# A change to a kernel

A Trainium2 kernel in raw Bass. Each change is traced through the code before it is run; then its result is given, and at the end why.

## The inputs

From the reference program:

~~~python
D_MODEL = 1024
BATCH = 1
SEQ = 128
DEPTH = 2
DEC_BATCH = 1
DEC_SEQ = 256
PAST_LEN = 128
GRID_W = 64
N_BRANCH = 4
BRANCH_W = D_MODEL // 4
POOL_GROUPS = 4
POOL_GC = BRANCH_W // POOL_GROUPS
POOL_WINDOWS = (2, 4, 8, 16)
DA_HEADS = 4
DA_HD = BRANCH_W // DA_HEADS
DA_D = DA_HD // 2
FT_GROUPS = 4
FT_GC = BRANCH_W // FT_GROUPS
MLA_HEADS = 4
MLA_NOPE = 64
MLA_ROPE = 32
MLA_V = 64
MLA_QK = MLA_NOPE + MLA_ROPE
Q_LORA = 192
KV_LORA = 128
FFN_HIDDEN = 2816
CONV_W = 3
ROPE_BASE = 10000.0
EPS = 1e-6
Q_BLOCK = 128
GATE_COLS = N_BRANCH * D_MODEL
POOL_COLS = BRANCH_W
DA_COLS = 3 * DA_HEADS * DA_HD
FT_COLS = BRANCH_W
MLA_COLS = Q_LORA + KV_LORA + MLA_ROPE
IN_COLS = GATE_COLS + POOL_COLS + DA_COLS + FT_COLS + MLA_COLS
IN_SPLITS = [GATE_COLS, GATE_COLS + POOL_COLS, GATE_COLS + POOL_COLS + DA_COLS,
             GATE_COLS + POOL_COLS + DA_COLS + FT_COLS]
kernel_name = 'hybrid_diffusion_prefix_trunk_step'
~~~

The reference program's inputs, by name, type and shape:

~~~text
x_prompt: float32 [1, 128, 1024]
x_sample: float32 [1, 256, 1024]
c: float32 [1, 1024]
c_ctx: float32 [1024]
cache_diff_k: float32 [1, 2, 128, 4, 64]
cache_diff_v: float32 [1, 2, 128, 4, 64]
cache_mla_ckv: float32 [1, 2, 128, 128]
cache_mla_krope: float32 [1, 2, 128, 32]
w_ada: float32 [2, 1024, 6144]
b_ada: float32 [2, 6144]
g_norm1: float32 [2, 1024]
g_norm2: float32 [2, 1024]
w_in: float32 [2, 1024, 5728]
pool_w: float32 [2, 4, 64, 64]
pool_scale: float32 [2, 256]
diff_qnorm: float32 [2, 32]
diff_knorm: float32 [2, 32]
diff_lambda: float32 [2, 4, 32]
diff_subln: float32 [2, 64]
mla_qa_norm: float32 [2, 192]
w_uq: float32 [2, 192, 384]
mla_kv_norm: float32 [2, 128]
w_ukv: float32 [2, 128, 512]
mla_qnorm: float32 [2, 96]
mla_knorm: float32 [2, 96]
w_branch: float32 [2, 4, 256, 1024]
w_out: float32 [2, 1024, 1024]
w_up: float32 [2, 1024, 5632]
conv_w: float32 [2, 3, 5632]
conv_b: float32 [2, 5632]
w_down: float32 [2, 2816, 1024]
~~~

## The kernel

This version passes the check below. Parts that the changes do not touch are left out, as marked.

~~~python
import math
from contextlib import ExitStack
import concourse.bass as bass
from concourse import mybir
F32 = mybir.dt.float32
F32R = mybir.dt.float32r
ACT = mybir.ActivationFunctionType
ALU = mybir.AluOpType
AX = mybir.AxisListType.X
P = 128
D = 1024
KD = D // P
DEPTH = 2
CTX, LAT, PAST = 128, 256, 128
GAP = 2
L0 = CTX + GAP
TOK = CTX + GAP + LAT
GRID_W = 64
HEADS = 4
HD = 64
DAD = 32
QKW = 96
NOPE, ROPE, VW = 64, 32, 64
QL, KVL = 192, 128
FFN = 2816
FB = FFN // P
EPS = 1e-6
WINDOWS = (2, 4, 8, 16)
UNIT = KD * P
SLOTS = 4
U_MIX, U_GATE, U_BR, U_OUT, U_UP, U_DN = 13, 32, 8, 8, 2 * FB, 3 * KD
G0 = U_MIX
B0 = G0 + U_GATE
O0 = B0 + U_BR
P0 = O0 + U_OUT
D0 = P0 + U_UP
UNITS = D0 + U_DN
SLOT_USES = [len(range(s, UNITS, SLOTS)) for s in range(SLOTS)]
ADA = 48
HEAD, ADA_M, ADA_S, ADA_E = 16, 32, 40, 48
HEAD_PARTS = ((0, 4), (4, 8), (8, 12), (12, 14), (14, 16))
ADA_STEP = [1, 1, 2] * 4 + [0] + [1] * 11
ADA_TAIL = 1
STRIP = 32
PREP_GATES = 8
ROPE_STEPS = (2, 4, 6, 8)
STEPS = 24
MIX = ["xa0", "xa1", "q0", "q1", "k0", "k1", "v0", "v1", "xc0", "xc1", "cq", "ckv", "cqr"]
PJ = {n: i for i, n in enumerate(("xa0", "xa1", "xc0", "xc1", "q0", "q1", "k0", "k1", "cq", "ckv", "cqr"))}
SPLIT_ORDER = (0, 1, 4, 5, 2, 3, 6, 7)
HEAD_PARAMS = 8 + 8 + ADA
PCOL, _n = {}, 0
for _name, _w in (("g1", 8), ("g2", 8), ("b_ada", ADA), ("conv_w", 3 * 2 * FB), ("conv_b", 2 * FB),
                  ("pool_scale", 2), ("qn", 1), ("kn", 1), ("subln", 1), ("one_minus_init", 1),
                  ("lam_init", 1), ("lam", 4 * DAD), ("qa_a", 1), ("qa_b", 1), ("kvn", 1),
                  ("mqn", 1), ("mkn", 1), ("w_uq_a", HEADS * QKW), ("w_uq_b", HEADS * QKW),
                  ("w_ukv", HEADS * (NOPE + VW)), ("pool_w", 2 * P)):
    PCOL[_name] = (_n, _n + _w)
    _n += _w
PW = _n
CCOL = {n: (i * P, (i + 1) * P) for i, n in enumerate(("ones", "ident", "ones32", "ones64", "rot"))}
CCOL["dft"] = (5 * P, 7 * P)
CCOL["cos"] = (7 * P, 9 * P)
CCOL["sin"] = (9 * P, 11 * P)
CW = 11 * P
TP_C, TP_L = 0, 4 * CTX
TF_C = TP_L + 4 * 2 * LAT
TF_L = TF_C + 2 * CTX
TW = TF_L + 2 * 2 * LAT
HC = 2 * PAST + HEADS * HD + PAST + PAST
ACT_OWN, DVE_OWN = 19, 178
class Links:
    def __init__(self, eng, sem, per_layer):
        self.eng, self.sem, self.per, self.n = eng, sem, per_layer, 0
        self.layer = 0
    def __call__(self, ins):
        self.n += 1
        return ins.then_inc(self.sem, 1)
    def wait(self, but=0):
        self.eng.wait_ge(self.sem, self.layer * self.per + self.n - but)
def program(nc, stream, ada_w, params, caches, consts, time_consts, x_in, cond,
            y_out, k_out, v_out, ckv_out, krope_out):
    ctx = ExitStack()
    with ctx:
        def tile(name, width, offset, dt=F32, parts=P):
            offset = -(-offset // 32) * 32
            return nc.alloc_sbuf_tensor_at(name, [parts, width], dt, offset=offset), offset + 4 * width
        def sem(name):
            return ctx.enter_context(nc.semaphore(name))
        def blocks(t, width=TOK):
            return t[:, :].rearrange("p (k t) -> p k t", t=width)
# ... lines 92 to 111 left out
        mod_t, o = tile("mod", ADA * 2, o)
# ... lines 113 to 129 left out
        br_t, o = tile("branch", 8 * TOK, o)
# ... lines 131 to 139 left out
        rt_t, rt_end = tile("rope_tmp", 2 * LAT, nc.sbuf_usable_end - 4 * 2 * LAT - 32)
# ... lines 141 to 144 left out
        mlo_t, o = tile("merged_lo", KD * TOK, o, F32R)
# ... lines 146 to 157 left out
        brl, brh = blocks(brl_t), blocks(brh_t)
        ghi, glo = blocks(ghi_t), blocks(glo_t)
        qm, km, kmp = blocks(qm_t), blocks(km_t), blocks(kmp_t, PAST)
        val, vm = blocks(val_t, HEADS * HD), blocks(vm_t, HEADS * VW)
        conds = blocks(conds_t, STRIP)
        condx = lamp_t[:, 0:2 * KD].rearrange("p (k c) -> p k c", c=2)
        heada, headb = blocks(heada_t, UNIT), blocks(headb_t, UNIT)
        head = [heada[:, a] for a in range(8)] + [headb[:, a] for a in range(6)] + [ada[0][:, :], ada[1][:, :]]
        mod, sc1, sc2 = blocks(mod_t, 2), blocks(sc1_t, 2), blocks(sc2_t, 2)
        gated = wide_t[:, :].rearrange("p (a n t) -> p a n t", a=2, n=4)
        msum = blocks(ms_t)
        branch_hi = [brh[:, SPLIT_ORDER.index(b)] if b < 6 else ahi[:, b] for b in range(8)]
        branch_bank = [[bank_of % 7 for bank_of in range(4 * d, 4 * d + 4)] for d in range(KD)]
        ftmp = ft_t[:, :].rearrange("p (a n t) -> p a n t", a=2, n=4)
        gates = [blocks(gate_a)[:, g] if g < PREP_GATES else blocks(gate_b)[:, g - PREP_GATES]
                 for g in range(U_GATE)]
        rs = blocks(rs_t, TOK + PAST)
        exps = wide_t[:, 4 * TOK:4 * TOK + 4 * 384].rearrange("p (a m k) -> p a m k", a=2, m=2)
        pts = (pt_t[:, :], pj_t[:, PJ["cq"] * TOK:PJ["cq"] * TOK + 3 * P])
        pt = [t.rearrange("p (k q) -> p k q", q=P) for t in pts]
        rsn = rs_t[:, 0:TOK]
        zz, fa = blocks(z_t, 2 * P), blocks(fa_t, 4 * P)
        wb = [(whi[s][:, :].rearrange("p (k m) -> p k m", m=P), wlo[s][:, :].rearrange("p (k m) -> p k m", m=P))
              for s in range(SLOTS)]
        wv = [(whi[s][:, :].rearrange("p (k m) -> p k m", m=2 * P), wlo[s][:, :].rearrange("p (k m) -> p k m", m=2 * P))
              for s in range(SLOTS)]
        small = sm[:, :]
        EPSC, NEGLAM, GSUB = small[:, 0:1], small[:, 1:2], small[:, 2:3]
        def pc(name, a=0, b=None, p0=0, p1=P):
            lo, hi = PCOL[name]
            return par[p0:p1, lo + a:(hi if b is None else lo + b)]
        def cc(name, p0=0, p1=P, a=0, b=None):
            lo, hi = CCOL[name]
            return cn[p0:p1, lo + a:(hi if b is None else lo + b)]
        bank = [ctx.enter_context(nc.psum_tensor(f"bank{i}", [P, 512], F32)) for i in range(8)]
        RANGES = ((0, CTX, 0), (L0, TOK, 1))
        TILES = (0, L0, L0 + P)
# ... lines 195 to 202 left out
        hi_ready, lo_ready, unit_done, ada_done = sem("hi_ready"), sem("lo_ready"), sem("unit_done"), sem("ada_done")
        act_own, dve_own, pool_own = sem("act_own"), sem("dve_own"), sem("pool_own")
        cond_exp, cond_ready, eps_ready, br_gap = sem("cond_exp"), sem("cond_ready"), sem("eps_ready"), sem("branch_gap")
        sq_ready, ss_done, rstd_ready, norm_full, norm_hi, norm_lo = (
            sem(n) for n in ("sq_ready", "ss_done", "rstd_ready", "norm_full", "norm_hi", "norm_lo"))
        mod_read = sem("mod_read")
# ... lines 209 to 218 left out
        scores_done, nm_ready, exp_done, probs_ready, turned, turned_out, av_done, av_out = (
            sem(n) for n in ("scores_done", "negmax_ready", "exp_done", "probs_ready", "turned", "turned_out",
                             "av_done", "av_out"))
        subsq, subss, subrs, sub_out = sem("sub_sq"), sem("sub_ss"), sem("sub_rstd"), sem("sub_out")
        br_hi, br_lo = sem("branch_hi"), sem("branch_lo")
        br_done, gated_ready, merged_ready, mrg_hi, mrg_lo = (
            sem(n) for n in ("branch_done", "gated_ready", "merged_ready", "merged_hi", "merged_lo"))
        x1_ready, x2_ready = sem("x1_ready"), sem("x2_ready")
        tap1, conv_g, conv_v, mlp_tanh, mlp_full, mlp_hi, mlp_lo = (
            sem(n) for n in ("tap1", "conv_gate", "conv_val", "mlp_tanh", "mlp_full", "mlp_hi", "mlp_lo"))
        FROM = 1
        block = ctx.enter_context(nc.Block())
        @block.sync
        def _(sp):
            def load_head(a, at):
                part = next(n for n, (a0, a1) in enumerate(HEAD_PARTS) if a0 <= a < a1)
                sp.dma_start(head[a], ada_w[at, :, :].rearrange("a p n -> (a p) n")).then_inc(head_loaded[part], 16)
# ... lines 236 to 241 left out
            for l in range(DEPTH):
                def load_ada(a):
                    sp.wait_ge(ada_done, l * ADA + a - 1)
                    row = l * (ADA - HEAD) + DEPTH * HEAD + a - HEAD
                    sp.dma_start(ada[a % 2][:, :], ada_w[row:row + 1, :, :].rearrange("a p n -> (a p) n")
                                 ).then_inc(ada_loaded[a % 2], 16)
                def load_unit(u, i=0):
                    sp.wait_ge(unit_done, FROM + l * UNITS + i * SLOTS + max(u - SLOTS + 1, 0))
                    row = l * UNITS + i * SLOTS + u
                    sp.dma_start(raw[u % SLOTS][:, :],
                                 stream[row:row + 1, :, :].rearrange("a p n -> (a p) n")
                                 ).then_inc(raw_loaded[u % SLOTS], 16)
                def load_params(c0, c1, done):
                    sp.dma_start(par[:, c0:c1], params[l:l + 1, :, c0:c1].rearrange("a p n -> (a p) n")).then_inc(done, 16)
                sp.wait_ge(x2_ready, FROM + l * KD)
                load_params(0, HEAD_PARAMS, head_par_loaded)
# ... lines 258 to 298 left out
            for k0, k1 in ((0, 6), (6, 7), (7, 8)):
                sp.wait_ge(x2_ready, FROM + (DEPTH - 1) * KD + k1)
                sp.dma_start(y_out[:, k0 * TOK:k1 * TOK], x_t[:, k0 * TOK:k1 * TOK]).then_inc(y_stored, 16)
            sp.wait_ge(y_stored, 48)
            sp.wait_ge(stored, 16 * 4 * DEPTH)
        @block.gpsimd
        def _(pool):
            nc.gpsimd.memset(small[:, 0:1], EPS).then_inc(eps_ready, 1)
            own = Links(pool, pool_own, KD * 2)
            for l in range(DEPTH):
                own.layer = l
                own.n = 0
                pool.wait_ge(da_normed, l * 4 + 4)
                pool.dma_start(k_out[l:l + 1, :, :].rearrange("a p n -> (a p) n").rearrange("p (b t) -> p b t", t=CTX),
                               pj[:, PJ["k0"]:PJ["k1"] + 1, 0:CTX]).then_inc(stored, 16)
                pool.dma_start(v_out[l:l + 1, :, :].rearrange("a p n -> (a p) n"), val[:, 0, :]).then_inc(stored, 16)
                pool.dma_start(krope_out[l:l + 1, :, :].rearrange("a p n -> (a p) n"),
                               pj[NOPE:QKW, PJ["cqr"], 0:CTX]).then_inc(stored, 16)
                pool.wait_ge(ckv_normed, l + 1)
                pool.dma_start(ckv_out[l:l + 1, :, :].rearrange("a p n -> (a p) n"),
                               pj[:, PJ["ckv"], 0:CTX]).then_inc(stored, 16)
                pool.wait_ge(stored, l * 64 + 64)
                for d in range(KD):
                    s = d % 2
                    pool.wait_ge(gated_ready, FROM + (l * KD + d + 1) * 4)
                    if d >= 2:
                        pool.wait_ge(mrg_lo, l * KD + d - 1)
                    own(nc.gpsimd.tensor_tensor(gated[:, s, 0, :], gated[:, s, 0, :], gated[:, s, 1, :], ALU.add))
                    own(nc.gpsimd.tensor_tensor(gated[:, s, 2, :], gated[:, s, 2, :], gated[:, s, 3, :], ALU.add))
                    own.wait()
                    nc.gpsimd.tensor_tensor(msum[:, s, :], gated[:, s, 0, :], gated[:, s, 2, :], ALU.add).then_inc(merged_ready, 1)
        @block.scalar
        def _(act):
            def A(out, in_, func, **kw):
                return nc.scalar.activation(out, in_, func, **kw)
            def logs():
                nc.scalar.preload_act_table_set("natural_log_exp_and_others")
            def tanhs():
                nc.scalar.preload_act_table_set("exp_and_others")
# ... lines 338 to 341 left out
            def square(k):
                A(wide[:, k:k + 2, :], x[:, k:k + 2, :], ACT.Square).then_inc(sq_ready, 1)
# ... lines 344 to 347 left out
            for l in range(DEPTH):
                own.layer = l
                own.n = 0
                def split(u, i=0):
                    s = u % SLOTS
                    act.wait_ge(raw_loaded[s], 16 * (l * SLOT_USES[s] + i + u // SLOTS + 1))
                    act.wait_ge(unit_done, FROM + l * UNITS + i * SLOTS + max(u - SLOTS + 1, 0))
                    A(whi[s][:, :], raw[s][:, :], ACT.Copy).then_inc(hi_ready, 1)
                def rstds(items, after={}):
                    for i in range(len(items) + 1):
                        if i < len(items):
                            out, ss, width, ready, (semaphore, count) = items[i]
                            act.wait_ge(semaphore, count)
                            own(A(out, ss, ACT.Ln, scale=1.0 / width, bias=EPSC[0:out.shape[0]]))
                        if i >= 1:
                            out, ready = items[i - 1][0], items[i - 1][3]
                            own.wait(1 if i < len(items) else 0)
                            A(out, out, ACT.Exp, scale=-0.5).then_inc(ready, 1)
                        if i in after:
                            after[i]()
                def norm(n):
                    shift = mod[:, 0:8, :] if n == 0 else mod[:, 24:32, :]
                    act.wait_ge(ss_done, l * 2 + n + 1)
                    own(A(rsn, bank[4][:, 0:TOK], ACT.Ln, scale=1.0 / D, bias=EPSC))
                    own.wait()
                    A(rsn, rsn, ACT.Exp, scale=-0.5).then_inc(rstd_ready, 1)
                    if n == 0:
                        split(0)
                        split(1)
                    else:
                        tanhs()
                        split(P0 + 2)
                    for k in range(KD):
                        act.wait_ge(norm_full, (l * 2 + n) * KD + k + 1)
                        for a, e, c in RANGES:
                            ins = A(ahi[:, k, a:e], wide[:, k, a:e], ACT.Identity, bias=shift[:, k, c:c + 1])
                        ins.then_inc(norm_hi, 1)
# ... lines 385 to 388 left out
                for u in range(U_MIX):
                    split(u + 2)
                    act.wait_ge(unit_done, FROM + l * UNITS + u + 1)
                    name = MIX[u]
                    if name in PJ:
# ... lines 394 to 402 left out
                def gate(g):
                    u = G0 + g
                    act.wait_ge(unit_done, FROM + l * UNITS + u + 1)
                    if g < PREP_GATES:
                        A(gates[g], bank[u % 2][:, 0:TOK], ACT.Copy).then_inc(gate_ready, 1)
                    else:
                        A(gates[g], bank[u % 2][:, 0:TOK], ACT.Tanh, scale=0.5).then_inc(gate_ready, 1)
# ... lines 410 to 466 left out
                def turn_out(i):
                    act.wait_ge(turned, l * STEPS + i + 1)
                    act.wait_ge(av_done, FROM + l * STEPS // 2 + i // 2)
                    n = P if (i // 4) % 3 == 0 else 3 * P
                    A(pts[i % 2][:, 0:n], bank[4][:, 0:n], ACT.Copy).then_inc(turned_out, 1)
                def split_branch(n):
                    b = SPLIT_ORDER[n]
                    A(branch_hi[b], br[:, b, :], ACT.Copy).then_inc(br_hi, 1)
# ... lines 475 to 513 left out
                for d in range(KD + 1):
                    if d < KD:
                        split(B0 + d + 2)
                    if d >= 1:
                        act.wait_ge(merged_ready, l * KD + d)
                        A(mhi[:, d - 1, :], msum[:, (d - 1) % 2, :], ACT.Copy, scale=0.5).then_inc(mrg_hi, 1)
                for d in range(KD):
                    split(O0 + d + 2)
                    if d in (3, 5, 7):
                        act.wait_ge(x1_ready, FROM + l * KD + d - 1)
                        square(d - 3)
                logs()
                act.wait_ge(x1_ready, FROM + l * KD + KD)
                square(KD - 2)
                norm(1)
                for i in range(FB // 2):
                    for j in range(2):
# ... lines 531 to 533 left out
                        split(u + 3, i)
                        act.wait_ge(unit_done, FROM + l * UNITS + i * SLOTS + u + 2)
                        act.wait_ge(mlp_lo, FROM + l * FB + i * 2 + j)
                        for m in range(2):
# ... lines 538 to 556 left out
        def _(dve):
            V = nc.vector
            setup = sem("setup")
            V.memset(conds_t[:, :], 0.0).then_inc(setup, 1)
            dve.wait_ge(cond_exp, 1)
            V.tensor_scalar(condx, condx, 1.0, None, ALU.add).then_inc(setup, 1)
            dve.wait_ge(setup, 2)
            V.reciprocal(condx, condx).then_inc(setup, 1)
            dve.wait_ge(setup, 3)
            V.tensor_tensor(conds[:, :, 0:2], condx, cond_t[:, :].rearrange("p (k c) -> p k c", c=2), ALU.mult).then_inc(cond_ready, 1)
            for s in (unit_done, x1_ready, x2_ready, av_done, av_out, turned_out, mla_roped, da_roped, gated_ready,
                      mod_read):
# ... lines 569 to 572 left out
            own = Links(dve, dve_own, DVE_OWN)
            for l in range(DEPTH):
                own.layer = l
                own.n = 0
                def split(u, i=0):
                    s = u % SLOTS
                    dve.wait_ge(hi_ready, l * UNITS + i * SLOTS + u + 1)
                    V.tensor_tensor(wlo[s][:, :], raw[s][:, :], whi[s][:, :].bitcast(F32), ALU.subtract).then_inc(lo_ready, 1)
                def low(out, full, high):
                    return V.tensor_tensor(out, full, high.bitcast(F32), ALU.subtract)
                def modulation(g, k0, k1, c0=0):
                    w = (k1 - k0) * STRIP
                    dve.wait_ge(ada_done, l * ADA + (HEAD, ADA_M, ADA_S, ADA_E)[g])
                    own.wait()
                    V.transpose(rt_t[:, 0:w], bank[7][:, c0:c0 + w]).then_inc(mod_read, 1)
                    dve.wait_ge(mod_read, FROM + 4 * l + g + 1)
                    own(V.tensor_tensor(mod[:, k0:k1, :], turned_mod[:, 0:k1 - k0, 0:2],
                                        pc("b_ada", k0, k1).unsqueeze(2).to_broadcast([P, k1 - k0, 2]), ALU.add))
                def scales(out, k0, gain):
                    own.wait()
                    own(V.scalar_tensor_tensor(out, mod[:, k0:k0 + KD, :], 1.0,
                                               pc(gain).unsqueeze(2).to_broadcast([P, KD, 2]), ALU.add, ALU.mult))
                def norm(n):
                    scale, shift = (sc1, mod[:, 0:8, :]) if n == 0 else (sc2, mod[:, 24:32, :])
                    if n == 0:
                        split(0)
                        split(1)
                        dve.wait_ge(head_par_loaded, 16 * l + 16)
                        modulation(0, 0, 16)
                        scales(sc1, 8, "g1")
                    for t in (ahi, alo):
                        own(V.memset(t[:, :, CTX:L0].bitcast(F32), 0.0))
                    own.wait()
                    dve.wait_ge(rstd_ready, l * 2 + n + 1)
                    for k in range(KD + 1):
                        if k < KD:
                            for a, b, c in RANGES:
                                ins = V.scalar_tensor_tensor(wide[:, k, a:b], x[:, k, a:b], scale[:, k, c:c + 1],
                                                             rsn[:, a:b], ALU.mult, ALU.mult)
                            ins.then_inc(norm_full, 1)
                        if k >= 1:
                            dve.wait_ge(norm_hi, (l * 2 + n) * KD + k)
                            for a, b, c in RANGES:
                                ins = V.scalar_tensor_tensor(alo[:, k - 1, a:b], wide[:, k - 1, a:b], shift[:, k - 1, c:c + 1],
                                                             ahi[:, k - 1, a:b].bitcast(F32), ALU.add, ALU.subtract)
                            ins.then_inc(norm_lo, 1)
                norm(0)
                V.memset(br[:, :, CTX:L0], 0.0).then_inc(br_gap, 1)
# ... lines 621 to 623 left out
                own(V.tensor_tensor(lp, lam[:, :, 0, :], lam[:, :, 1, :], ALU.mult))
                own.wait()
                V.reduce_sum(small[:, 4:6], lp, AX).then_inc(lam_prod, 1)
                dve.wait_ge(lam_exp, l + 1)
                own(V.tensor_tensor(small[:, 1:2], small[:, 7:8], small[:, 6:7], ALU.subtract))
                own.wait()
                own(V.tensor_tensor(NEGLAM, NEGLAM, pc("lam_init"), ALU.subtract))
                own(V.tensor_tensor(GSUB, pc("subln"), pc("one_minus_init"), ALU.mult))
                for u in range(U_MIX):
                    split(u + 2)
                for i, (name, gain) in enumerate((("q0", "qn"), ("q1", "qn"), ("k0", "kn"), ("k1", "kn"))):
                    dve.wait_ge(prs, l * 6 + i + 1)
                    r = pj[:, PJ[name], :]
                    V.scalar_tensor_tensor(r, r, pc(gain), rs_t[:, i * TOK:(i + 1) * TOK], ALU.mult, ALU.mult).then_inc(da_normed, 1)
                dve.wait_ge(prs, l * 6 + 5)
                r = pj[:, PJ["cq"], :]
# ... lines 640 to 642 left out
                dve.wait_ge(prs, l * 6 + 6)
                own.wait()
                r = pj[:, PJ["ckv"], :]
                V.scalar_tensor_tensor(r, r, pc("kvn"), z_t[:, 0:TOK], ALU.mult, ALU.mult).then_inc(ckv_normed, 1)
                split(G0 + 2)
                split(G0 + 3)
                for i, (n0, n1) in enumerate((("q0", "q1"), ("k0", "k1"))):
# ... lines 650 to 656 left out
                    own(V.tensor_tensor(xs, xs, cc("cos").unsqueeze(1).to_broadcast([P, 2, LAT]), ALU.mult))
                    own.wait()
                    V.tensor_tensor(xs, xs, tmp, ALU.add).then_inc(da_roped, 1)
                split(G0 + 4)
# ... lines 661 to 681 left out
                V.scalar_tensor_tensor(kmp_t[0:QKW, :], kmp_t[0:QKW, :], pc("mkn", p1=QKW),
                                       rs_t[0:QKW, 4 * TOK:4 * TOK + 512], ALU.mult, ALU.mult).then_inc(uk_normed, 1)
                split(G0 + 7)
                split(G0 + 8)
                split(G0 + 9)
                def attention_out(i):
                    n, c0 = (2 if i < 12 else 6), TILES[(i // 4) % 3]
                    dve.wait_ge(av_done, FROM + (l * STEPS + i + 1) // 2)
                    V.tensor_copy(br[:, n:n + 2, c0:c0 + P],
                                  bank[5][:, 0:2 * P].rearrange("p (b t) -> p b t", b=2)).then_inc(av_out, 1)
                def rope(i):
                    t, h = (qm, km)[i // 2], 2 * (i % 2)
# ... lines 694 to 702 left out
                    own(V.tensor_tensor(xs, xs, cc("cos", NOPE, QKW).unsqueeze(1).to_broadcast([ROPE, 2, LAT]), ALU.mult))
                    own.wait()
                    V.tensor_tensor(xs, xs, tmp, ALU.add).then_inc(mla_roped, 1)
                def low_branch(n):
                    b = SPLIT_ORDER[n]
                    dve.wait_ge(br_hi, l * 8 + n + 1)
                    low(brl[:, b, :], br[:, b, :], branch_hi[b]).then_inc(br_lo, 1)
                for i in range(STEPS):
# ... lines 711 to 715 left out
                    mx, nm, su, ri = (small[:, c + 2 * q:c + 2 * q + maps] for q in range(4))
                    dve.wait_ge(scores_done, l * STEPS + i + 1)
                    for m in range(maps):
                        own(V.reduce_max(small[:, c + m:c + m + 1], bank[2 + m][:, 0:n], AX))
                    own.wait()
                    V.tensor_scalar(nm, mx, -scale, None, ALU.mult).then_inc(nm_ready, 1)
                    dve.wait_ge(exp_done, l * STEPS + i + 1)
                    own(V.reciprocal(ri, su))
                    own.wait()
                    a0 = exps[:, i % 2, 0, 0:n]
                    if maps == 2:
                        own(V.tensor_tensor(ri[:, 1:2], ri[:, 1:2], NEGLAM, ALU.mult))
                        own(V.tensor_scalar(a0, a0, ri[:, 0:1], None, ALU.mult))
                        own.wait()
                        V.scalar_tensor_tensor(a0, exps[:, i % 2, 1, 0:n], ri[:, 1:2], a0, ALU.mult, ALU.add).then_inc(probs_ready, 1)
                    else:
                        V.tensor_scalar(a0, a0, ri[:, 0:1], None, ALU.mult).then_inc(probs_ready, 1)
                    if i == 15:
                        dve.wait_ge(av_out, FROM + l * 6 + 3)
                        for b in range(2):
                            dve.wait_ge(subrs, l * 2 + b + 1)
                            r = br[:, 2 + b, :]
                            V.scalar_tensor_tensor(r, r, GSUB, wide[:, 2 + b, :], ALU.mult, ALU.mult).then_inc(sub_out, 1)
                    if i >= 1 and (i - 1) % 4 == 3:
                        attention_out(i - 1)
                    if i == 12:
                        modulation(1, 16, 32)
                    if 3 <= i < 7:
                        low_branch(i - 3)
                    if i in ROPE_STEPS:
                        rope(ROPE_STEPS.index(i))
                    if i in (18, 19):
                        low_branch(i - 14)
                attention_out(STEPS - 1)
                modulation(2, 32, 40)
                scales(sc2, 32, "g2")
                low_branch(6)
                low_branch(7)
                def merged_low(d):
                    dve.wait_ge(mrg_hi, l * KD + d + 1)
                    V.scalar_tensor_tensor(mlo[:, d, :], msum[:, d % 2, :], 0.5, mhi[:, d, :].bitcast(F32),
                                           ALU.mult, ALU.subtract).then_inc(mrg_lo, 1)
                for d in range(KD):
                    for n in range(4):
                        if n < 3:
                            dve.wait_ge(br_done, (l * KD + d) * 3 + n + 1)
                        else:
                            dve.wait_ge(unit_done, FROM + l * UNITS + B0 + d + 1)
                        if d >= 2:
                            dve.wait_ge(merged_ready, l * KD + d - 1)
                        V.scalar_tensor_tensor(gated[:, d % 2, n, :], gates[n * KD + d], 1.0,
                                               bank[branch_bank[d][n]][:, 0:TOK],
                                               ALU.add, ALU.mult).then_inc(gated_ready, 1)
                    split(B0 + d + 2)
                    if d >= 1:
                        merged_low(d - 1)
                merged_low(KD - 1)
                def residual(d, b, gate0, done):
                    for a, e, c in RANGES:
                        ins = V.scalar_tensor_tensor(x[:, d, a:e], bank[b][:, a:e], mod[:, gate0 + d, c:c + 1], x[:, d, a:e],
                                                     ALU.mult, ALU.add)
                    ins.then_inc(done, 1)
                for d in range(KD):
                    split(O0 + d + 2)
                    dve.wait_ge(unit_done, FROM + l * UNITS + O0 + d + 1)
                    residual(d, d % 4, 16, x1_ready)
                split(P0 + 2)
                norm(1)
                modulation(3, 40, 48, 256)
                for i in range(FB // 2):
                    for j in range(2):
                        u = P0 + 2 * j
                        p = l * FB + i * 2 + j
                        f = ftmp[:, j]
                        split(u + 3, i)
                        for m in range(2):
                            dve.wait_ge(tap1, 2 * p + m + 1)
                            b = bank[2 * j + m]
                            col = i * 4 + 2 * j + m
                            own(V.scalar_tensor_tensor(f[:, m, 1:TOK], b[:, 0:TOK - 1], pc("conv_w", col, col + 1),
                                                       f[:, m, 1:TOK], ALU.mult, ALU.add))
                            own.wait()
                            V.scalar_tensor_tensor(f[:, m, 0:TOK - 1], b[:, 1:TOK], pc("conv_w", 4 * FB + col, 4 * FB + col + 1),
                                                   f[:, m, 0:TOK - 1], ALU.mult, ALU.add).then_inc((conv_g, conv_v)[m], 1)
                        dve.wait_ge(mlp_tanh, p + 1)
                        own(V.scalar_tensor_tensor(f[:, 2, :], f[:, 2, :], 1.0, f[:, 0, :], ALU.add, ALU.mult))
                        own.wait()
                        dve.wait_ge(conv_v, FROM + p + 2)
                        V.scalar_tensor_tensor(f[:, 3, :], f[:, 2, :], 0.5, f[:, 1, :], ALU.mult, ALU.mult).then_inc(mlp_full, 1)
                        split(u + 4, i)
                        dve.wait_ge(mlp_hi, p + 1)
                        low(glo[:, i * 2 + j, :], f[:, 3, :],
                            ghi[:, i * 2 + j, :]).then_inc(mlp_lo, 1)
                for d in range(KD):
                    for u in range(3 * d, 3 * d + 3):
                        if u + 3 < U_DN:
                            split(D0 + u + 3)
                    dve.wait_ge(unit_done, FROM + l * UNITS + D0 + 3 * d + 3)
                    residual(d, d % 4, 40, x2_ready)
                assert own.n == DVE_OWN, own.n
        @block.tensor
        def _(pe):
            T = nc.tensor
            def modulate(w, a):
                n, c0, k = 2 * P, 2 * P * (a // KD % 2), a % KD
                for strip in range(4):
                    p0 = STRIP * strip
                    ins = T.matmul(bank[7][p0:p0 + STRIP, c0:c0 + n], conds[:, k, :], w[:, strip * n:(strip + 1) * n],
                                   start=k == 0, stop=k == KD - 1)
                ins.then_inc(ada_done, 1)
            pe.wait_ge(cond_ready, 1)
            pe.wait_ge(ones_loaded, 16)
            for l in range(DEPTH):
                def unit_ready(u, i=0):
                    pe.wait_ge(hi_ready, l * UNITS + i * SLOTS + u + 1)
                    pe.wait_ge(lo_ready, l * UNITS + i * SLOTS + u + 1)
                def dense(out, u, ws, hi, lo, first=True, last=True):
                    s = u % SLOTS
                    n = len(ws)
                    for k, w in enumerate(ws):
                        T.matmul(out, wb[s][0][:, w, :], hi[k], start=first and k == 0, stop=False)
                        T.matmul(out, wb[s][0][:, w, :], lo[k], start=False, stop=False)
                        ins = T.matmul(out, wb[s][1][:, w, :], hi[k], start=False, stop=last and k == n - 1)
                    return ins
                HI = [ahi[:, k, :] for k in range(KD)]
                LO = [alo[:, k, :] for k in range(KD)]
                def pair(u, b, hi, lo, wait):
                    unit_ready(u)
                    unit_ready(u + 1)
                    for k in range(KD):
                        wait(k)
                        for q in range(2):
                            ins = dense(bank[b + q][:, 0:TOK], u + q, [k], hi[k:k + 1], lo[k:k + 1], k == 0, k == KD - 1)
                            if k == KD - 1:
                                ins.then_inc(unit_done, 1)
                def ada_units(a0, a1):
                    for a in range(a0, a1):
                        pe.wait_ge(ada_loaded[a % 2], 16 * (l * ((ADA - HEAD) // 2) + (a - HEAD) // 2 + 1))
                        modulate(ada[a % 2], a)
                def square_sums(n):
                    for k in range(KD):
                        if k % 2 == 0:
                            pe.wait_ge(sq_ready, (l * 2 + n) * 4 + k // 2 + 1)
                        ins = T.matmul(bank[4][:, 0:TOK], cc("ones"), wide[:, k, :], start=k == 0, stop=k == KD - 1)
                    ins.then_inc(ss_done, 1)
                pe.wait_ge(mod_read, FROM + 4 * l)
                for n, (a0, a1) in enumerate(HEAD_PARTS):
                    pe.wait_ge(head_loaded[n], (l + 1) * 16 * (a1 - a0))
                    for a in range(a0, a1):
                        modulate(head[a], a)
                    if n == 0:
                        square_sums(0)
                pair(0, 0, HI, LO, lambda k: pe.wait_ge(norm_lo, l * 2 * KD + k + 1))
                def values(u):
                    unit_ready(u)
                    unit_ready(u + 1)
                    half = KD // 2
                    for t, c0 in enumerate(TILES):
                        if t != 1:
                            pe.wait_ge(mix_out, l * U_MIX + u - 1 + t // 2)
                        out = bank[(u + t // 2) % 2][:, (t % 2) * 2 * P:(t % 2) * 2 * P + 2 * P]
                        for k in range(KD):
                            h, lw = ahi[:, k, c0:c0 + P], alo[:, k, c0:c0 + P]
                            wh, wl = wv[(u + k // half) % SLOTS]
                            T.matmul(out, h, wh[:, k % half, :], start=k == 0, stop=False)
                            T.matmul(out, h, wl[:, k % half, :], start=False, stop=False)
                            ins = T.matmul(out, lw, wh[:, k % half, :], start=False, stop=k == KD - 1)
                            if t == 2 and k in (half - 1, KD - 1):
                                ins.then_inc(unit_done, 1)
                for u in range(2, U_MIX):
                    if MIX[u] == "v0":
                        values(u)
                    elif MIX[u] in PJ:
                        unit_ready(u)
                        pe.wait_ge(mix_out, l * U_MIX + u - 1)
                        dense(bank[u % 2][:, 0:TOK], u, range(KD), HI, LO).then_inc(unit_done, 1)
                def gate(g):
                    u = G0 + g
                    unit_ready(u)
                    if g < 2:
                        pe.wait_ge(mix_out, (l + 1) * U_MIX)
                    else:
                        pe.wait_ge(gate_ready, l * U_GATE + g - 1)
                    dense(bank[u % 2][:, 0:TOK], u, range(KD), HI, LO).then_inc(unit_done, 1)
                pe.wait_ge(consts_loaded, 16)
                for i in range(4):
# ... lines 902 to 906 left out
                pe.wait_ge(psq, l * 7 + 7)
                pe.wait_ge(mod_read, FROM + 4 * l + 1)
                T.matmul(bank[7][:, 0:TOK], cc("ones"), wide[:, 6, :], start=True, stop=True).then_inc(pss, 1)
                gate(0)
# ... lines 911 to 937 left out
                def latent_values(t):
                    src = ca[:, 512:512 + PAST] if t == 3 else pj[:, PJ["ckv"], TILES[t]:TILES[t] + P]
                    return T.matmul(bank[3][:, (t % 2) * 256:(t % 2) * 256 + 256].rearrange("p (h c) -> p h c", h=HEADS),
                                    src, wk[:, :, NOPE:], start=True, stop=True)
# ... lines 942 to 1016 left out
                def turn(i):
                    pe.wait_ge(probs_ready, l * STEPS + i + 1)
                    pe.wait_ge(turned_out, FROM + l * STEPS + i)
                    n = 1 if (i // 4) % 3 == 0 else 3
                    for k in range(n):
                        ins = T.transpose(bank[4][:, k * P:(k + 1) * P], exps[:, i % 2, 0, k * P:(k + 1) * P], cc("ident"))
                    ins.then_inc(turned, 1)
                def weigh(i):
                    qt, h0 = (i // 4) % 3, i % 4 - 1
                    pe.wait_ge(turned_out, FROM + l * STEPS + i + 1)
                    if h0 == 0:
                        pe.wait_ge(av_out, FROM + l * 6 + i // 4)
                    blocks_of = (0,) if qt == 0 else (1, 2, 3)
                    for k, t in enumerate(blocks_of):
                        for h in (h0, h0 + 1):
                            out = bank[5][(h % 2) * HD:(h % 2) * HD + HD, (h // 2) * P:(h // 2) * P + P]
                            hs = slice(h * HD, (h + 1) * HD)
                            if i >= 12:
                                v = vm[:, t, hs]
                            elif t < 3:
                                v = val[:, t, hs]
                            else:
                                v = ca[:, 256 + h * HD:256 + (h + 1) * HD]
                            ins = T.matmul(out, v, pt[h % 2][:, k, :], start=k == 0, stop=k == len(blocks_of) - 1)
                    ins.then_inc(av_done, 1)
                def rotate(i):
                    t, h = (qm, km)[i // 2], 2 * (i % 2)
                    pe.wait_ge(uk_normed, (l + 1) * 5)
                    pe.wait_ge(mla_roped, FROM + l * 4 + i)
                    T.matmul(bank[6][NOPE:QKW, :].rearrange("p (b t) -> p b t", b=2), cc("rot", 0, QKW, NOPE, QKW),
                             t[0:QKW, h:h + 2, L0:TOK], start=True, stop=True).then_inc(mrot_done, 1)
                for i in range(STEPS):
# ... lines 1049 to 1056 left out
                        pe.wait_ge(subsq, l + 1)
                        for b in range(2):
                            T.matmul(bank[(6, 3)[b]][:, 0:TOK], cc("ones64"), wide[:, b, :], start=True, stop=True).then_inc(subss, 1)
                    gate(PREP_GATES + i)
                    if i >= 2 and i % 2 == 0:
                        weigh(i - 1)
                    if i == 13:
                        pe.wait_ge(mod_read, FROM + 4 * l + 2)
                    ada_units(HEAD + sum(ADA_STEP[:i]), HEAD + sum(ADA_STEP[:i + 1]))
                ada_units(HEAD + sum(ADA_STEP), HEAD + sum(ADA_STEP) + ADA_TAIL)
                turn(STEPS - 1)
                def branch(d, n):
                    use = 4 * d + n
                    if use >= 7:
                        pe.wait_ge(gated_ready, FROM + l * KD * 4 + use - 6)
                    else:
                        semaphore, count = ((gate_ready, (l + 1) * U_GATE), (gate_ready, (l + 1) * U_GATE),
                                            (exp_done, (l + 1) * STEPS), (exp_done, (l + 1) * STEPS),
                                            (turned_out, FROM + (l + 1) * STEPS), (av_out, FROM + (l + 1) * 6),
                                            (subrs, (l + 1) * 2))[use]
                        pe.wait_ge(semaphore, count)
                    pe.wait_ge(br_lo, l * 8 + (2, 6, 4, 8)[n])
                    ins = dense(bank[branch_bank[d][n]][:, 0:TOK], B0 + d, (2 * n, 2 * n + 1),
                                branch_hi[2 * n:2 * n + 2], [brl[:, 2 * n, :], brl[:, 2 * n + 1, :]])
                    ins.then_inc(br_done if n < 3 else unit_done, 1)
                unit_ready(B0)
                for n in range(3):
                    branch(0, n)
                weigh(STEPS - 1)
                branch(0, 3)
                for d in range(1, KD):
                    unit_ready(B0 + d)
                    for n in range(4):
                        branch(d, n)
                MH = [mhi[:, k, :] for k in range(KD)]
                ML = [mlo[:, k, :] for k in range(KD)]
                pair(O0, 0, MH, ML, lambda k: pe.wait_ge(mrg_lo, l * KD + k + 1))
                for d in range(2, KD):
                    unit_ready(O0 + d)
                    if d >= SLOTS:
                        pe.wait_ge(x1_ready, FROM + l * KD + d - SLOTS + 1)
                    dense(bank[d % 4][:, 0:TOK], O0 + d, range(KD), MH, ML).then_inc(unit_done, 1)
                square_sums(1)
                ada_units(HEAD + sum(ADA_STEP) + ADA_TAIL, ADA_E)
                pair(P0, 0, HI, LO, lambda k: pe.wait_ge(norm_lo, (l * 2 + 1) * KD + k + 1))
                for j in range(2, SLOTS):
                    unit_ready(P0 + j)
                    dense(bank[j][:, 0:TOK], P0 + j, range(KD), HI, LO).then_inc(unit_done, 1)
                for i in range(U_UP // SLOTS - 1):
                    for j in range(SLOTS):
                        unit_ready(P0 + SLOTS + j, i)
                        pe.wait_ge((conv_g, conv_v)[j % 2], FROM + l * FB + i * 2 + 2 + j // 2)
                        dense(bank[j][:, 0:TOK], P0 + j, range(KD), HI, LO).then_inc(unit_done, 1)
                for i in range(2):
                    for d in range(4):
                        pe.wait_ge(x2_ready, FROM + l * KD + i * (d + 1))
                        for q in range(3):
# ... lines 1114 to 1116 left out
                            n = min(KD, FB - k0)
                            pe.wait_ge(mlp_lo, FROM + 1 + l * FB + k0 + n)
                            dense(bank[d][:, 0:TOK], u, range(n), [ghi[:, k0 + k, :] for k in range(n)],
                                  [glo[:, k0 + k, :] for k in range(n)], first=q == 0, last=q == 2).then_inc(unit_done, 1)
def _constants():
    import numpy as np
    f = np.float32
    cn = np.zeros((P, CW), f)
    def put(name, a):
        cn[:a.shape[0], CCOL[name][0]:CCOL[name][0] + a.shape[1]] = a
# ... lines 1127 to 1140 left out
    for name, fn in (("cos", np.cos), ("sin", np.sin)):
        rows = fn((t // GRID_W).astype(f)[None, :] * inv[:, None])
        cols = fn((t % GRID_W).astype(f)[None, :] * inv[:, None])
        put(name, np.tile(np.concatenate([rows, rows, cols, cols]), (4, 1)))
# ... lines 1145 to 1161 left out
def kernel(**inputs):
# ... lines 1163 to 1167 left out
    def units(a, n):
        k = a.shape[0] // P
        return a.reshape(k, P, n, P).transpose(2, 1, 0, 3).reshape(n, P, k * P)
# ... lines 1171 to 1174 left out
    for l in range(DEPTH):
# ... lines 1176 to 1196 left out
        own = DEPTH * HEAD + l * (ADA - HEAD)
        ada[l * HEAD:(l + 1) * HEAD] = m[:HEAD]
        ada[own:own + ADA - HEAD] = m[HEAD:]
        def put(name, a):
            a = np.asarray(a)
            par[l, :a.shape[0], PCOL[name][0]:PCOL[name][0] + a.shape[1]] = a
# ... lines 1203 to 1208 left out
        put("qn", np.tile(w["diff_qnorm"][l], 4)[:, None])
        put("kn", np.tile(w["diff_knorm"][l], 4)[:, None])
        put("subln", np.tile(w["diff_subln"][l], 2)[:, None])
# ... lines 1212 to 1241 left out
    args = {k: nc.dram_tensor(k, v.shape, F32, kind="ExternalInput").ap() for k, v in arrays.items()}
    args |= {k: nc.dram_tensor(k, v, F32, kind="ExternalOutput").ap() for k, v in outs.items()}
# ... lines 1244 to 1254 left out
~~~

## The check

Each version is built for the chip and then run in the instruction-level simulator with its race detector on. The run must end, and the outputs must be finite and agree with the reference within bounds. A version can fail by a data race, a semaphore race, a deadlock, NaN or inf, wrong values, a read of memory that it has not written, or a refusal by the build. The simulator fills memory that was never written with NaN and refuses most reads of bytes that still belong to an earlier tile. The race detector takes semaphore waits and drains, with what follows from them, as order. Queue order serves between TensorE's matmuls and transposes, except in the row-tile case below; on another engine it does not order a compute instruction's write after an earlier compute instruction's read, whatever the distance. It also counts as data races, when nothing orders them, two engines on one PSUM bank and 32-partition quadrant, reads included; two matmuls from different row tiles of one tiling mode into one bank and quadrant; and two Pool instructions in which different Q7 cores both read or both write the same 16 partitions, the cores being counted from each operand's start partition. A wait on an engine's compute instruction covers its earlier compute instructions. Most reads of SBUF or PSUM bytes last written under another tensor's name are refused, padding included.

## Change 1, to the kernel above

~~~diff
--- before.py
+++ after.py
@@ -48,6 +48,9 @@
 MIX = ["xa0", "xa1", "q0", "q1", "k0", "k1", "v0", "v1", "xc0", "xc1", "cq", "ckv", "cqr"]
 PJ = {n: i for i, n in enumerate(("xa0", "xa1", "xc0", "xc1", "q0", "q1", "k0", "k1", "cq", "ckv", "cqr"))}
 SPLIT_ORDER = (0, 1, 4, 5, 2, 3, 6, 7)
+BRANCH = [(d, n) for d in range(2) for n in range(3)] + [(0, 3), (1, 3)] + [(d, n) for d in range(2, KD) for n in range(4)]
+BRANCH_BANK = [(0, 1, 3, 6, 2, 4, 5)[use % 7] for use in range(len(BRANCH))]
+MERGED_AT = [BRANCH.index((d, 3)) + 1 for d in range(KD)]
 HEAD_PARAMS = 8 + 8 + ADA
 PCOL, _n = {}, 0
 for _name, _w in (("g1", 8), ("g2", 8), ("b_ada", ADA), ("conv_w", 3 * 2 * FB), ("conv_b", 2 * FB),
@@ -167,7 +170,7 @@
         gated = wide_t[:, :].rearrange("p (a n t) -> p a n t", a=2, n=4)
         msum = blocks(ms_t)
         branch_hi = [brh[:, SPLIT_ORDER.index(b)] if b < 6 else ahi[:, b] for b in range(8)]
-        branch_bank = [[bank_of % 7 for bank_of in range(4 * d, 4 * d + 4)] for d in range(KD)]
+        branch_bank = [BRANCH_BANK[BRANCH.index((d, n))] for d in range(KD) for n in range(4)]
         ftmp = ft_t[:, :].rearrange("p (a n t) -> p a n t", a=2, n=4)
         gates = [blocks(gate_a)[:, g] if g < PREP_GATES else blocks(gate_b)[:, g - PREP_GATES]
                  for g in range(U_GATE)]
@@ -320,7 +323,7 @@
                 pool.wait_ge(stored, l * 64 + 64)
                 for d in range(KD):
                     s = d % 2
-                    pool.wait_ge(gated_ready, FROM + (l * KD + d + 1) * 4)
+                    pool.wait_ge(gated_ready, FROM + l * KD * 4 + MERGED_AT[d])
                     if d >= 2:
                         pool.wait_ge(mrg_lo, l * KD + d - 1)
                     own(nc.gpsimd.tensor_tensor(gated[:, s, 0, :], gated[:, s, 0, :], gated[:, s, 1, :], ALU.add))
@@ -747,27 +750,25 @@
                     if i in (18, 19):
                         low_branch(i - 14)
                 attention_out(STEPS - 1)
-                modulation(2, 32, 40)
-                scales(sc2, 32, "g2")
                 low_branch(6)
                 low_branch(7)
                 def merged_low(d):
                     dve.wait_ge(mrg_hi, l * KD + d + 1)
                     V.scalar_tensor_tensor(mlo[:, d, :], msum[:, d % 2, :], 0.5, mhi[:, d, :].bitcast(F32),
                                            ALU.mult, ALU.subtract).then_inc(mrg_lo, 1)
-                for d in range(KD):
-                    for n in range(4):
-                        if n < 3:
-                            dve.wait_ge(br_done, (l * KD + d) * 3 + n + 1)
-                        else:
-                            dve.wait_ge(unit_done, FROM + l * UNITS + B0 + d + 1)
-                        if d >= 2:
-                            dve.wait_ge(merged_ready, l * KD + d - 1)
-                        V.scalar_tensor_tensor(gated[:, d % 2, n, :], gates[n * KD + d], 1.0,
-                                               bank[branch_bank[d][n]][:, 0:TOK],
-                                               ALU.add, ALU.mult).then_inc(gated_ready, 1)
-                    split(B0 + d + 2)
-                    if d >= 1:
+                for d, n in BRANCH:
+                    if n == 0:
+                        split(B0 + d + 2)
+                    if n < 3:
+                        dve.wait_ge(br_done, (l * KD + d) * 3 + n + 1)
+                    else:
+                        dve.wait_ge(unit_done, FROM + l * UNITS + B0 + d + 1)
+                    if d >= 2:
+                        dve.wait_ge(merged_ready, l * KD + d - 1)
+                    V.scalar_tensor_tensor(gated[:, d % 2, n, :], gates[n * KD + d], 1.0,
+                                           bank[branch_bank[4 * d + n]][:, 0:TOK],
+                                           ALU.add, ALU.mult).then_inc(gated_ready, 1)
+                    if n == 3 and d >= 1:
                         merged_low(d - 1)
                 merged_low(KD - 1)
                 def residual(d, b, gate0, done):
@@ -779,6 +780,9 @@
                     split(O0 + d + 2)
                     dve.wait_ge(unit_done, FROM + l * UNITS + O0 + d + 1)
                     residual(d, d % 4, 16, x1_ready)
+                    if d == 0:
+                        modulation(2, 32, 40)
+                        scales(sc2, 32, "g2")
                 split(P0 + 2)
                 norm(1)
                 modulation(3, 40, 48, 256)
@@ -1066,28 +1070,25 @@
                 ada_units(HEAD + sum(ADA_STEP), HEAD + sum(ADA_STEP) + ADA_TAIL)
                 turn(STEPS - 1)
                 def branch(d, n):
-                    use = 4 * d + n
+                    use = BRANCH.index((d, n))
                     if use >= 7:
                         pe.wait_ge(gated_ready, FROM + l * KD * 4 + use - 6)
                     else:
                         semaphore, count = ((gate_ready, (l + 1) * U_GATE), (gate_ready, (l + 1) * U_GATE),
-                                            (exp_done, (l + 1) * STEPS), (exp_done, (l + 1) * STEPS),
-                                            (turned_out, FROM + (l + 1) * STEPS), (av_out, FROM + (l + 1) * 6),
-                                            (subrs, (l + 1) * 2))[use]
+                                            (exp_done, (l + 1) * STEPS), (subrs, (l + 1) * 2),
+                                            (exp_done, (l + 1) * STEPS), (turned_out, FROM + (l + 1) * STEPS),
+                                            (av_out, FROM + (l + 1) * 6))[use]
                         pe.wait_ge(semaphore, count)
                     pe.wait_ge(br_lo, l * 8 + (2, 6, 4, 8)[n])
-                    ins = dense(bank[branch_bank[d][n]][:, 0:TOK], B0 + d, (2 * n, 2 * n + 1),
+                    ins = dense(bank[branch_bank[4 * d + n]][:, 0:TOK], B0 + d, (2 * n, 2 * n + 1),
                                 branch_hi[2 * n:2 * n + 2], [brl[:, 2 * n, :], brl[:, 2 * n + 1, :]])
                     ins.then_inc(br_done if n < 3 else unit_done, 1)
-                unit_ready(B0)
-                for n in range(3):
-                    branch(0, n)
-                weigh(STEPS - 1)
-                branch(0, 3)
-                for d in range(1, KD):
-                    unit_ready(B0 + d)
-                    for n in range(4):
-                        branch(d, n)
+                for d, n in BRANCH:
+                    if n == 0:
+                        unit_ready(B0 + d)
+                    branch(d, n)
+                    if (d, n) == (1, 0):
+                        weigh(STEPS - 1)
                 MH = [mhi[:, k, :] for k in range(KD)]
                 ML = [mlo[:, k, :] for k in range(KD)]
                 pair(O0, 0, MH, ML, lambda k: pe.wait_ge(mrg_lo, l * KD + k + 1))
~~~

### Trace

1. The hunks in order.
- Constants: `BRANCH`, `BRANCH_BANK` and `MERGED_AT` are new.
- `branch_bank` becomes a flat list, index `4*d+n`.
- Pool: the `gated_ready` target uses `MERGED_AT[d]`.
- DVE: `modulation(2, 32, 40)` and `scales(sc2, ...)` leave the place after `attention_out(STEPS - 1)`. The gating loop walks `BRANCH`, with `split(B0 + d + 2)` at n=0 and `merged_low(d - 1)` at n=3.
- DVE output projection: after `residual(0, ...)` come the moved modulation and scales (bank 7, `rt_t`, `mod`, `sc2`, `mod_read`).
- PE: `branch` takes `use` from `BRANCH`. The first-use waits are permuted, and `weigh(STEPS - 1)` follows `(1, 0)`.

2. The order by hand. Uses 0–7 are (0,0), (0,1), (0,2), (1,0), (1,1), (1,2), (0,3), (1,3); use 8 is (2,0) and use 31 is (7,3). Their banks are 0,1,3,6,2,4,5,0, then 1. `MERGED_AT` is 7, 8, 12, 16, ..., 32. The list has 6+2+24 = 32 entries, so the next layer's base `l * KD * 4` still fits.

3. Does each first use of a bank have the right wait? Use 0 (bank 0) and use 1 (bank 1) wait for all 32 `gate_ready`. Use 2 (bank 3) waits for the last `exp_done`, an ACT increment that follows ACT's earlier reads; DVE's `reduce_max` precedes the `nm_ready` that the softmax pipeline hands to ACT. Use 3 (bank 6) waits for `subrs` at 2(l+1). Use 4 (bank 2) waits for `exp_done`, use 5 (bank 4) for `turned_out`, use 6 (bank 5) for `av_out`. These are the same bank and semaphore pairings as before, in a new order.

4. Bank reuse. Use 7 returns to bank 0 and waits for `gated_ready` at FROM+32l+1, DVE's read of use 0. Use 8 needs 2, and use 31 (bank of use 24) needs 25. DVE reads in `BRANCH` order, so the count names the right read. The skill page on PSUM warns that two engines on one bank and quadrant collide even at disjoint columns, so banks are the unit here; the wait covers the whole bank.

5. Do the DVE targets match PE's increments? `br_done` rises at (0,0), (0,1), (0,2), (1,0), (1,1), (1,2): 1 to 6. The DVE target for (1,0) is 3+0+1 = 4, for (1,2) it is 6, for (2,0) it is 7. `unit_done` rises at (0,3) and then (1,3): targets B0+1 and B0+2. Both agree, and no unit completes out of order.

6. Can the later `weigh(23)` close a cycle? Before it, PE needs `br_lo` 2, 6, 4 and 2 for its first four branches. DVE gives four at i=3..6 and two at i=18, 19, all before `attention_out(23)`. `(1, 0)` needs `unit_ready(B0 + 1)`; the visible pre-loop splits reach G0+9, and the loop's own split line is left out. The unchanged branch schedule also starts DVE's explicit branch splits at B0+2, so B0+1 has to come from the part before it. Its slot needs only units through B0-3, gates already done. Then `weigh(23)` brings `av_done` to FROM+12(l+1), `attention_out(23)` runs, ACT splits branches 6 and 7, and DVE reaches `br_lo` 8 before (0,3) needs it. No cycle there.

7. Weight slots. DVE now does `split(B0+2)` before reading use 0. ACT's d=0 split needs units through B0-2, the last of them a gate. At (1,0), `split(B0+3)` needs units through B0-1; ACT reaches it before its first `merged_ready` wait. At (2,0), `split(B0+4)` needs (0,3) done and ACT past mhi 0. Pool starts that merge at `gated_ready` 7, already issued. At (7,0), `split(B0+9)` needs units through B0+5 and ACT past merged 5; `merged_low(3)` ran at (4,3), which lets Pool do d=5. The slot's old readers are covered through `unit_done` and then `hi_ready`.

8. Is a `gated` slot overwritten early? d=0 and d=1 own slots 0 and 1. At (2,0) DVE waits for `merged_ready` 1 and at (3,0) for 2, Pool's final reads. Pool for d=0 starts at 7 entries, which include all four d=0 parts; for d=1 at 8. Slot 1 overlays `exps`: (1,0) waits for `br_done` 4, and PE issued `turn(23)` before every branch. PE completes in program order by the skill page on TensorE, so the `exps` reads are finished.

9. `msum`: Pool d=2 waits for `mrg_lo` 1, from `merged_low(0)` at (1,3). `merged_low(7)` comes after the loop and needs ACT's last copy, which needs Pool at 32. This closes.

10. The moved modulation reads bank 7 columns 0–255 and waits for `ada_done` 40. `sum(ADA_STEP)` is 16+0+11 = 27, so PE reaches unit 43 before `turn(23)`; units 40–43 write the same bank's upper half. Could they run beside DVE's transpose? DVE is past `residual(0)`, hence past O0's `unit_done`, which PE issues later. Units 44–47 follow `square_sums(1)`, whose last `sq_ready` follows `x1_ready` 8, and that follows the modulation on DVE. Both sides are ordered without a direct `mod_read` wait.

11. Bank 7 has no branch use, and O0–O7 use banks 0–3. Unit 40's `start` clears written bits of the bank, not data, so the lower half remains readable. `mod_read` counts 0, 1, 2, 3 per layer keep their order. The i==13 PE wait is for the second one only.

12. The small operands. `residual(0)` to `residual(7)` read mod columns 16–23, from modulation 1; the moved code writes 32–39. `own.wait()` precedes the transpose and the scale, a `mod_read` wait precedes the add, and `norm(1)` waits on `own` before reading `sc2`. The number of `own` calls is unchanged, so `DVE_OWN` holds at 178.

13. Does `rt_t` collide with live data at the new time? It sits 2080 bytes below the SBUF end. `mlo_t` takes 8·386·4 = 12352 bytes at an `o` whose value is left out, and PE still reads `mlo` during O1–O7. An overlap would turn the transpose into a race. The printed lines do not establish one, and the address arithmetic cannot be completed.

14. The branch reorder has matching counts, banks and slots throughout. The riskiest visible new access, the bank 7 transpose during the output projection, is closed by `act.wait_ge(x1_ready, FROM + l * KD + KD)` ahead of the last square. The unseen placement of `rope_tmp` against `merged_lo` remains the main doubt; a data race would be the likeliest failure. The forecast is a pass.

Verdict before the run: it passes the check (chance of passing: 71 in 100).

### Result

The version failed with a data race.

~~~text
PsumBankConflict: PSUM bank conflict (core 0): PE WRITE(bank0) and the earlier DVE READ(bank0) both use PSUM bank 0, partitions 0-31, and nothing orders them: the earlier instruction is DVE instruction #328 and engine PE is only synchronized with DVE instructions through #327.
Prior Instruction I-3638 : DVE TensorScalarPtr wait:S[merged_ready]>=6 out=[dt.float32@wide_69_set+1544:[[3088, 128], [1, 386]]] in=[dt.float32@gates_a_77_set+2702:[[3088, 128], [1, 386]], 1, dt.float32@bank0_set:[[512, 128], [1, 386]]] op0=AluOpType.add reverse0=False op1=AluOpType.mult reverse1=False apply_transpose=False is_tensor_scalar_addr=False is_scalar_tensor_tensor=True is_tensor_tensor_scan=False negate_second_output=False  update:S[gated_ready]++1
Current Instruction I-7578 :  PE Matmult wait:S[merged_lo]>=1 out=[dt.float32@bank0_set:[[512, 128], [1, 386]]] in=[dt.float32r@merged_hi_94_set:[[3088, 128], [1, 386]], dt.float32r@w_hi1_57_set:[[1024, 128], [1, 128]]] start_tensor_calc=True stop_tensor_calc=False tile_size=(128, 128) tile_position=(0, 0) 
~~~

## Trying a fix

PE's O0 matmul into bank 0 waits only for `merged_lo` 1, while DVE #328 reads that bank. The read's `merged_ready` 6, `gates_a` offset 7·386 and `wide` offset 4·386 name branch (7,0), use 28, bank 28 % 7 = 0. Before the change `split(B0 + d + 2)` followed all four reads, so `unit_ready(O0 + 1)` covered them through `lo_ready`. The change moved it to `n == 0`: split O0+1, #327, now precedes use 28. Use 29, (7,1), leaves bank 1 equally open for O0+1. `pair` needs use 29's increment: FROM + 32l + 30, which covers use 28 too. A PE wait keeps the new split order. O0+2 and O0+3 are split after the branch loop, so `unit_ready` still covers banks 2 and 3.

~~~diff
--- before.py
+++ after.py
@@ -1092,4 +1092,5 @@
                 MH = [mhi[:, k, :] for k in range(KD)]
                 ML = [mlo[:, k, :] for k in range(KD)]
+                pe.wait_ge(gated_ready, FROM + l * KD * 4 + BRANCH.index((KD - 1, 1)) + 1)
                 pair(O0, 0, MH, ML, lambda k: pe.wait_ge(mrg_lo, l * KD + k + 1))
                 for d in range(2, KD):
~~~

The new target is 31 in layer 0 and 63 in layer 1, after DVE's reads of both banks. PE has issued every branch before this wait, and neither read depends on O0, so no cycle arises. No increment or own count changes. The remaining risk is the moved modulation: its `rt_t` may overlap `merged_lo` or another live tile at left-out addresses, a fault that the first race could have hidden. A pass is likelier than not. Chance of passing: 80 in 100.

The patched version failed with a data race.

~~~text
RaceCondition: Single-core race (core 0)
WRITE(rope_tmp_91) without proper synchronization with prior op READ(merged_lo_95) which is PE instruction #1779, but this WRITE is only synchronized with PE instructions through #1777.
Prior Instruction I-7632 :  PE Matmult out=[dt.float32@bank1_set:[[512, 128], [1, 386]]] in=[dt.float32r@merged_lo_95_set+2702:[[3088, 128], [1, 386]], dt.float32r@w_hi2_60_set+896:[[1024, 128], [1, 128]]] start_tensor_calc=False stop_tensor_calc=False tile_size=(128, 128) tile_position=(0, 0) 
Current Instruction I-3659 : DVE StreamTranspose wait:S[dve_own]>=107 out=[dt.float32@rope_tmp_91_set:[[512, 128], [1, 256]]] in=[dt.float32@bank7_set:[[512, 128], [1, 256]]]  update:S[mod_read]++1
~~~

### A second try, on top of the first

The bank race is gone; a fault that it hid now shows. The current instruction is the moved `modulation(2, 32, 40)`: DVE transposes bank 7 columns 0–255 into `rope_tmp`. PE #1779 reads `merged_lo` from element 2702 = 7·386, block 7, into bank 1: O0+1's last `k` step in `pair`. DVE has waited only for O0's `unit_done`, which matches PE #1777. The two tiles evidently overlap, and O2 to O7 read block 7 as well, so a wait for O0+1 would not do: the scratch write would still spoil their operand. The transpose must follow O7's `unit_done`. After `residual(7)` it would race units 44–47 on bank 7, since `x1_ready` 8 would precede it. Between that wait and `residual(7)`, both sides are ordered.

~~~diff
--- before.py
+++ after.py
@@ -780,8 +780,8 @@
                     split(O0 + d + 2)
                     dve.wait_ge(unit_done, FROM + l * UNITS + O0 + d + 1)
-                    residual(d, d % 4, 16, x1_ready)
-                    if d == 0:
+                    if d == KD - 1:
                         modulation(2, 32, 40)
                         scales(sc2, 32, "g2")
+                    residual(d, d % 4, 16, x1_ready)
                 split(P0 + 2)
                 norm(1)
~~~

At d = 7 the wait for O7's `unit_done` covers every PE read of `merged_lo`. `residual(7)` then raises `x1_ready` to 8 after the transpose, ahead of the last square and units 44–47. The `own` total stays 178, and the `mod_read` order stays. `norm(1)` still waits for `sc2`. What remains is another left-out overlap or a second-layer fault not yet reached; neither shows in printed lines, so a pass is likely. Chance of passing: 88 in 100.

The patched version passed the check.

The pass confirms both orders, on the printed sizes and in the simulator; the patched version was not run on a chip. It cures both faults and keeps the branch order and the modulation out of the branch phase. It gives up the modulation's overlap with O1 to O7. O0 also waits for use 29, which only O0+1 needs. "waits only for `merged_lo` 1" is false: `pair` first calls `unit_ready` for O0 and O0+1. "The transpose must follow O7's `unit_done`" is true only of a place in the output projection and of a write to these bytes of `rope_tmp`: the old place, ahead of the first `merged_low`, was safe too.

## Why change 1 failed

Two engines may not use one PSUM bank and quadrant without an order between them, reads included; the check enforces this, and the skill page on PSUM says that the hardware does not stall. A chip could be harmed: a collision, or the sum overwritten before its read.

The second fault falls under another rule: a scratch tile may use the bytes that it shares with a live tile only before those bytes are filled or after their last read. Before the change `modulation(2, 32, 40)` ran ahead of the first `merged_low`, so `merged_lo` held nothing that was still to be read. At `residual(0)` it was full and still to be read, so a chip could compute later outputs from overwritten values.

The trace in hindsight. Step 11 has the banks right but stops short: "Bank 7 has no branch use, and O0–O7 use banks 0–3." It set the output banks against bank 7 and never against the last branch uses. Uses 28 to 31 have banks 0, 1, 3, 6, so the pair reopens two banks that are still to be read.

Step 7 had the deciding line in hand, `split(B0+9)` at (7,0), but treated it as a matter of weight slots. Recognising B0+9 as O0+1, and listing what its `lo_ready` covered before and after the move, would have shown that the d=7 gatings dropped out. The first `mrg_lo` count to cover them, 7 from `merged_low(6)`, comes only at k=6. Step 4 checked reuse inside `BRANCH` only. Step 14 is false where it says that the reorder has matching "counts, banks and slots throughout": banks 0 and 1 were left open to the output projection.

Step 13 holds: it named the `rt_t` and `merged_lo` overlap and its consequence, though the first message hid it. The addresses were left out, so the overlap could not be proven, but the placement could be avoided. The patched version transposes after O7's `unit_done` and before `residual(7)`, which also keeps the `x1_ready` order that step 10 relied on for units 44–47.

To carry over. When a change moves an instruction that increments a semaphore ahead of other reads or writes on its engine, check every wait on that semaphore for the reads and writes it used to cover, including the next phase's first write to each PSUM bank. When it moves a write to a scratch tile, check which tiles sharing its bytes are live at the new time.
